# A change to a kernel

A Trainium2 kernel in Tile. Each change is traced through the code before it is run; then its result is given, and at the end why.

## The inputs

From the reference program:

~~~python
D_MODEL = 1024
BATCH = 1
SEQ = 256
DEPTH = 1
D_SSM = D_MODEL // 2
SSM_GROUP = 16
SSM_GROUPS = D_SSM // SSM_GROUP
SSM_STATE = 64
SSM_DT_MIN = 0.001
SSM_DT_MAX = 0.1
N_HEADS = 8
HEAD_DIM = 64
D_ATT = N_HEADS * HEAD_DIM
ROT_DIM = HEAD_DIM // 4
ROPE_THETA = 500000.0
MOBA_BLOCK = 256
MOBA_TOPK = 3
Q_CHUNK = 128
D_IN = D_SSM + 3 * D_ATT + 2 * D_MODEL
PEER_HEADS = 8
PEER_KEYS = 128
PEER_EXPERTS = PEER_KEYS * PEER_KEYS
PEER_QDIM = 256
PEER_HALF = PEER_QDIM // 2
PEER_TOPK = 16
PEER_CHUNK = 128
D_PLE = 256
EPS = 1e-6
NEG = -1e30
kernel_name = "hybrid_s5_moba_peer_block"
~~~

The reference program's inputs, by name, type and shape:

~~~text
x: float32 [1, 256, 1024]
p: float32 [1, 1, 256, 256]
positions: int32 [1, 256]
g_mix: float32 [1, 1024]
w_in: float32 [1, 1024, 4096]
ssm_log_dt: float32 [1, 32]
ssm_a_re: float32 [1, 32, 64]
ssm_a_im: float32 [1, 32, 64]
ssm_b_re: float32 [1, 32, 64, 16]
ssm_b_im: float32 [1, 32, 64, 16]
ssm_c_re: float32 [1, 32, 16, 64]
ssm_c_im: float32 [1, 32, 16, 64]
ssm_d: float32 [1, 512]
ssm_w_glu: float32 [1, 512, 512]
w_proj_ssm: float32 [1, 512, 1024]
w_proj_att: float32 [1, 512, 1024]
w_out: float32 [1, 1024, 1024]
g_ffn: float32 [1, 1024]
peer_w_q: float32 [1, 1024, 2048]
peer_keys1: float32 [1, 8, 128, 128]
peer_keys2: float32 [1, 8, 128, 128]
peer_u: float32 [1, 16384, 1024]
peer_v: float32 [1, 16384, 1024]
g_ple: float32 [1, 1024]
ple_w_gate: float32 [1, 1024, 1024]
ple_w_proj: float32 [1, 256, 1024]
g_final: float32 [1024]
~~~

## The kernel

This version passes the check below. Parts that the changes do not touch are left out, as marked.

~~~python
from contextlib import ExitStack
import numpy as np
import concourse.bass as bass
import concourse.tile as tile
from concourse import mybir
from concourse.masks import make_identity
from concourse._compat import with_exitstack
F32 = mybir.dt.float32
F32R = mybir.dt.float32r
F16 = mybir.dt.float16
BF16 = mybir.dt.bfloat16
I32 = mybir.dt.int32
U32 = mybir.dt.uint32
AF = mybir.ActivationFunctionType
ALU = mybir.AluOpType
AX = mybir.AxisListType
PSUM = bass.MemoryType.PSUM
P = 128
T = 256
NT = T // P
D = 1024
DC = D // P
EPS = 1e-6
NEG = -1e30
HD = 64
NH = 8
ROT = 16
NG = 16
NE = 128
TOPK = 16
NCAND = 50
PW = 1024
W0 = 64
ZEV = 'pool'
TAB_ACT = False
LEAD = 2
RMS_AT = 5
BW_AT = 6
TAB_AT = [1, 8, 16, 24]
X_AT = [7, 9, 12, 15, 18, 21, 24, 26]
Y_AT = [12, 14, 17, 20, 23, 26, 29, 31]
TURN_AT = [10, 14]
A_AT = [17, 20, 23, 26]
A_TURN = 2.5
A_OUT = 4
G_AT = [26.5, 31.5]
TAIL = 'ppgpgp'
NB = 8
TI = 4
NG_ = NB // TI
GSCALE = 2.0 ** 14
LO_P1 = 768
SEG = 4
QKV = 'CAA'
LO_U = [1024, 256, 256, 256]
LO_S1 = 1024
LO_S2 = 640
LO_V1 = 768
LO_V2 = 512
ADD1 = 'gpsimd'
ADD2 = 'vector'
LO_P2 = 512
LO_Q = 1024
LO_E = 384
S_LEAD = 2
V_LEAD = 2
LAST = 3
NS_POOL = 9
NQ = 4
PLAN2 = "ab0r123cd"
CAND_ROWS = [(0, 1, 16), (1, 1, 8), (2, 1, 5), (3, 1, 4), (4, 1, 3), (5, 3, 2), (8, 8, 1)]
SM = {}
_o = 0
for _n, _w in (("g_mix", 8), ("g_ffn", 8), ("g_ple", 8), ("g_final", 8), ("ssm_d", 4), ("a_re", 16),
               ("a_im", 16), ("log_dt", 16), ("b_re", 256), ("b_im", 256), ("c_re", 256), ("c_im", 256)):
    SM[_n] = (_o, _w)
    _o += _w
SMW = _o
@with_exitstack
def block_kernel(ctx, tc, xT_d, xn_d, small_d, pos_d, pT_d, w_in_d, glu_d, pssm_d, patt_d, wout_d, wq_d,
                 keys_d, u_d, v_d, gate_d, pproj_d, gfin_d, out_d, dbg=None):
    nc = tc.nc
    dbg = dbg or {}
    def dump(name, ap):
        if name in dbg:
            nc.sync.dma_start(dbg[name], ap)
    const = ctx.enter_context(tc.tile_pool(name="const", bufs=1))
    stream = ctx.enter_context(tc.tile_pool(name="stream", bufs=3))
    dram = ctx.enter_context(tc.tile_pool(name="dram", bufs=1, space=bass.MemoryType.DRAM))
    act = ctx.enter_context(tc.tile_pool(name="act", bufs=1))
    ident = const.tile([P, P], F32, name="ident")
    make_identity(nc, ident)
    ones = const.tile([P, P], F32, name="ones")
    nc.gpsimd.memset(ones, 1.0)
    mhalf = const.tile([P, NT], F32, name="mhalf")
    nc.gpsimd.memset(mhalf, -0.5)
    gains = const.tile([P, 36], F32, name="gains")
    nc.scalar.dma_start(gains, small_d[:, :36])
    posi = const.tile([P, NT], I32, name="posi")
    nc.gpsimd.dma_start(posi, pos_d)
    ssm_w = []
    def sm(n):
        o, w = SM[n]
        return gains[:, o:o + w] if o < 36 else ssm_w[0][:, o - 36:o - 36 + w]
    lo_cols = [LO_P1]
    def split(src, hi, lo, pool_cols=None):
        nc.scalar.activation(hi, src, AF.Copy)
        n = src.shape[-1]
        pc = n if pool_cols is None else pool_cols
        if pc > 0:
            nc.gpsimd.tensor_tensor(lo[:, :pc], src[:, :pc], hi.bitcast(F32)[:, :pc], ALU.subtract)
        if pc < n:
            nc.vector.tensor_tensor(lo[:, pc:], src[:, pc:], hi.bitcast(F32)[:, pc:], ALU.subtract)
    def fetch(src_d):
        nat = stream.tile([P, PW], F32, name="nat", bufs=3)
        nc.sync.dma_start(nat, src_d)
        return nat
    def piece(src_d, pool_cols=None, nat=None, at=None):
        if nat is None:
            nat = fetch(src_d)
        if at is None:
            hi = stream.tile([P, PW], F32R, name="whi")
            lo = stream.tile([P, PW], F32R, name="wlo")
        else:
            hi, lo = at
        split(nat, hi, lo, lo_cols[0] if pool_cols is None else pool_cols)
        return hi, lo
    def mm3(ps, pairs):
        n = len(pairs)
        for i, ((lh, ll), (rh, rl)) in enumerate(pairs):
            nc.tensor.matmul(ps, lh, rh, start=(i == 0), stop=False)
            nc.tensor.matmul(ps, lh, rl, start=False, stop=False)
        for i, ((lh, ll), (rh, rl)) in enumerate(pairs):
            nc.tensor.matmul(ps, ll, rh, start=False, stop=(i == n - 1))
    def mm_T(ps, pc, kc, nn, j, a):
        hi, lo = (z.rearrange("p (k n) -> p k n", k=kc) for z in pc)
        s = slice(j * P, (j + 1) * P)
        mm3(ps[:, :T], [((hi[:, k, s], lo[:, k, s]), (a[0][:, k, :], a[1][:, k, :])) for k in range(kc)])
    class Norm:
        def __init__(self, psp, tmp, src, tag, cb=3, eng=None):
            self.psp, self.tmp, self.src, self.tag, self.cb = psp, tmp, src, tag, cb
            self.eng = eng or nc.gpsimd
            if src is not None:
                self.ss = psp.tile([P, 512], F32, name="ss_" + tag, tag="C", bufs=cb)
        def add(self, sq, first, last):
            for t in range(NT):
                nc.tensor.matmul(self.ss[:, t:t + 1], sq[:, t * P:(t + 1) * P], ones[:, 0:1],
                                 start=first and t == 0, stop=last and t == NT - 1)
        def chunk(self, c):
            sq = self.tmp.tile([P, T], F32, name="sq" if c else "sqa")
            nc.scalar.activation(sq, self.src[:, c, :], AF.Square)
            if c == 0:
                self.acc = sq
            elif c < DC - 1:
                self.eng.tensor_tensor(self.acc, self.acc, sq, ALU.add)
            else:
                self.add(self.acc, True, False)
                self.add(sq, False, True)
        def rstd(self, r, rb=None):
            tmp = self.tmp
            with tc.high_priority():
                v = tmp.tile([P, NT], F32, name="rv")
                nc.vector.tensor_scalar(v, self.ss[:, :NT], 1.0 / D, EPS, ALU.mult, ALU.add)
                rs = tmp.tile([P, NT], F32, name="rs")
                nc.gpsimd.tensor_tensor(r, v, mhalf, ALU.pow)
                nc.vector.tensor_tensor(rs, r, r, ALU.mult)
                nc.vector.scalar_tensor_tensor(rs, rs, -0.5, v, ALU.mult, ALU.mult)
                nc.vector.scalar_tensor_tensor(r, rs, 1.5, r, ALU.add, ALU.mult)
                if rb is None:
                    return
                pb = self.psp.tile([P, 512], F32, name="rb_" + self.tag, tag="C", bufs=self.cb)
                for t in range(NT):
                    dg = tmp.tile([P, P], F32, name="dg")
                    nc.vector.tensor_scalar(dg, ident, r[:, t:t + 1], None, ALU.mult)
                    nc.tensor.matmul(pb[:, t * P:(t + 1) * P], ones, dg, start=True, stop=True)
                nc.vector.tensor_copy(rb, pb[:, :T])
    def gain_split(src, gname, hi, lo):
        g = sm(gname)
        for c in range(DC):
            nc.scalar.activation(hi[:, c, :], src[:, c, :], AF.Copy, scale=g[:, c:c + 1])
            nc.vector.scalar_tensor_tensor(lo[:, c, :], src[:, c, :], g[:, c:c + 1], hi[:, c, :].bitcast(F32),
                                           ALU.mult, ALU.subtract)
    def norm_split(tmp, src, rb, gname, hi, lo):
        g = sm(gname)
        for c in range(DC):
            n = tmp.tile([P, T], F32, name="nrm")
            nc.vector.scalar_tensor_tensor(n, src[:, c, :], g[:, c:c + 1], rb, ALU.mult, ALU.mult)
            nc.scalar.activation(hi[:, c, :], n, AF.Copy)
            (nc.gpsimd if c % NS_POOL == NS_POOL - 1 else nc.vector).tensor_tensor(
                lo[:, c, :], n, hi[:, c, :].bitcast(F32), ALU.subtract)
    def sincos(pool, shape, ang, tag):
        MAGIC = 12582912.0
        C1 = 6.28125
        C2 = float(np.float32(2 * np.pi - C1).view(np.int32) & -4096)
        C2 = float(np.array(int(np.float32(2 * np.pi - C1).view(np.int32)) & ~0xFFF, np.int32).view(np.float32))
        C3 = float(2 * np.pi - C1 - C2)
        k = pool.tile(shape, F32, name="k_" + tag)
        nc.vector.tensor_scalar(k, ang, 1.0 / (2 * np.pi), MAGIC, ALU.mult, ALU.add)
        nc.vector.tensor_scalar(k, k, MAGIC, None, ALU.subtract)
        r = pool.tile(shape, F32, name="r_" + tag)
        nc.vector.scalar_tensor_tensor(r, k, -C1, ang, ALU.mult, ALU.add)
        nc.vector.scalar_tensor_tensor(r, k, -C2, r, ALU.mult, ALU.add)
        nc.vector.scalar_tensor_tensor(r, k, -C3, r, ALU.mult, ALU.add)
        PI = float(np.nextafter(np.float32(np.pi), np.float32(0)))
        nc.vector.tensor_scalar(r, r, PI, -PI, ALU.min, ALU.max)
        s = pool.tile(shape, F32, name="s_" + tag)
        nc.scalar.activation(s, r, AF.Sin)
        c = pool.tile(shape, F32, name="c_" + tag)
        nc.vector.scalar_tensor_tensor(r, r, -1.0, r, ALU.mult, ALU.max)
        nc.vector.tensor_scalar(r, r, -1.0, float(np.pi / 2), ALU.mult, ALU.add)
        nc.scalar.activation(c, r, AF.Sin)
        return s, c
    h2 = (act.tile([P, DC, T], F32R, name="hhi"), act.tile([P, DC, T], F32R, name="hlo"))
    with ExitStack() as p1:
        ph1 = p1.enter_context(tc.tile_pool(name="ph1", bufs=1))
        tmp = p1.enter_context(tc.tile_pool(name="tmp", bufs=2))
        psp = p1.enter_context(tc.tile_pool(name="ps1", bufs=3, space=PSUM))
        def bank(tag, name):
            return psp.tile([P, 512], F32, name=name, tag=tag, bufs=2 if tag == "A" else 3)
        hT = h2
        first = stream.tile([P, PW], F32, name="nat", bufs=3)
        nc.sync.dma_start(first[:, :512], w_in_d[0][:, :512])
        xT = act.tile([P, DC, T], F32, name="xT", tag="x")
        for c in range(0, DC, 2):
            nc.sync.dma_start(xT[:, c:c + 2, :], xT_d[:, c:c + 2, :])
            if c == 2:
                nc.sync.dma_start(first[:, 512:], w_in_d[0][:, 512:])
        ahead = []
        def cut():
            if todo:
                src, pool_cols = todo.pop(0)
                ahead.append(piece(src, pool_cols))
        def take():
            while len(ahead) < LEAD + 1 and todo:
                cut()
            return ahead.pop(0)
        todo = [(w_in_d[i], LO_U[i] if i < 4 else LO_P1) for i in range(32)]
        for n, x in enumerate(TAIL):
            todo.append(((glu_d if x == "g" else patt_d)[TAIL[:n].count(x)], LO_P2))
        todo.pop(0)
        hi, lo = (stream.tile([P, PW], F32R, name=n) for n in ("whi", "wlo"))
        for h in range(2):
            hs = slice(h * 512, (h + 1) * 512)
            split(first[:, hs], hi[:, hs], lo[:, hs], LO_U[0] // 2)
        ahead.append((hi, lo))
        gain_split(xT, "g_mix", hT[0], hT[1])
        cut()
        u_s = ph1.tile([P, 4, T], F32, name="u_s")
        ups = [bank("AABB"[k], "up") for k in range(4)]
        rstd = ph1.tile([P, NT], F32, name="rstd")
        rbc = ph1.tile([P, T], F32, name="rbc")
        nm = Norm(psp, tmp, None, "mix")
        nm.ss = ph1.tile([P, NT], F32, name="ssx")
        ssq = ph1.tile([P, NT, SEG], F32, name="ssq")
        xn = ph1.tile([P, NT, D], F32, name="xn", tag="g0")
        nc.sync.dma_start(xn, xn_d)
        cut()
        w = D // SEG
        xs = ph1.tile([P, w], F32, name="xs", tag="g1")
        with tc.high_priority():
            for t in range(NT):
                for i in range(SEG):
                    nc.scalar.activation(xs, xn[:, t, i * w:(i + 1) * w], AF.Square, accum_out=ssq[:, t, i:i + 1])
            nc.vector.tensor_reduce(nm.ss, ssq, AX.X, ALU.add)
        s1 = p1.enter_context(tc.tile_pool(name="ssm_s", bufs=1))
        ssm_w.append(s1.tile([P, SMW - 36], F32, name="ssm_w"))
        nc.gpsimd.dma_start(ssm_w[0][:, :48], small_d[:, 36:84])
        nc.sync.dma_start(ssm_w[0][:, 48:], small_d[:, 84:])
        def st(name):
            return s1.tile([P, NG], F32, name=name)
# ... lines 271 to 293 left out
        bblk = ph1.tile([P, 2, NG, 2, 16], F32, name="bblk", tag="ys")
        cblk = s1.tile([P, 2, NG, 2, 16], F32, name="cblk")
# ... lines 296 to 301 left out
        mm = ph1.tile([P, 4, NG, 16], F32, name="mm", tag="yl")
# ... lines 303 to 315 left out
        bw = s1.tile([P, 2, 4, P], F32, name="bw")
        def in_matrix():
            for ri in range(2):
                ps = bank("C", "bwp")
                for k in range(4):
                    nc.tensor.transpose(ps[:, k * P:(k + 1) * P],
                                        bblk[:, ri, 4 * k:4 * k + 4].rearrange("p a b c -> p (a b c)"), ident)
                nc.vector.tensor_copy(bw[:, ri].rearrange("p a b -> p (a b)"), ps)
        MAGIC = 12582912.0
# ... lines 325 to 330 left out
        tii = s1.tile([P, T], I32, name="tii")
        nc.gpsimd.iota(tii, pattern=[[1, T]], base=0, channel_multiplier=0)
        tio = s1.tile([P, T], F32, name="tio")
        nc.vector.tensor_copy(tio, tii)
        hpi = s1.tile([P, 1], F32, name="hpi")
        nc.gpsimd.memset(hpi, float(np.pi / 2))
        ec = s1.tile([P, NG, T], F32, name="ec")
        es = s1.tile([P, NG, T], F32, name="es")
        def tables(k):
            km = s1.tile([P, 4, T], F32, name="km")
            an = s1.tile([P, 4, T], F32, name="an")
            ks = slice(4 * k, 4 * k + 4)
            for q in range(4):
                g = 4 * k + q
                if TAB_ACT:
                    nc.scalar.activation(km[:, q], tio, AF.Copy, bias=MAGIC, scale=fturn[:, g:g + 1])
                else:
                    nc.vector.tensor_scalar(km[:, q], tio, fturn[:, g:g + 1], MAGIC, ALU.mult, ALU.add)
            if TAB_ACT:
                nc.scalar.activation(km, km, AF.Copy, bias=-MAGIC)
            else:
                nc.vector.tensor_scalar(km, km, MAGIC, None, ALU.subtract)
            for q in range(4):
# ... lines 354 to 362 left out
        rp = p1.enter_context(tc.tile_pool(name="rope", bufs=1))
        posf = rp.tile([P, NT], F32, name="posf")
        nc.vector.tensor_copy(posf, posi)
        ang = rp.tile([P, NT, 8], F32, name="ang")
# ... lines 367 to 370 left out
        ssp = p1.enter_context(tc.tile_pool(name="ssm_p", bufs=2))
        gat = [ph1.tile([P, DC, T], F32, name=f"gat{i}", tag=f"g{i}") for i in range(2)]
        y_s = ph1.tile([P, 4, T], F32, name="y_s", tag="ys")
        yh = (ph1.tile([P, 4, T], F32R, name="yhi", tag="b4"), ph1.tile([P, 4, T], F32R, name="ylo", tag="yl"))
        pairs = {}
        def ssm_in(n):
            k, pr = n // 2, n % 2
            g0 = 2 * n
            wc = ssp.tile([P, 2, 2, T], F32, name="wc")
            ws = ssp.tile([P, 2, 2, T], F32, name="ws")
# ... lines 381 to 393 left out
            gt = ssp.tile([P, 2, 2, T], F32, name="gt", bufs=1)
# ... lines 395 to 421 left out
        qk = [ph1.tile([P, NT, 512], F32, name=f"qk{i}", tag=f"n{i}") for i in range(2)]
        v_sb = ph1.tile([P, NT, 512], F32, name="v_sb", tag="b4")
        qkT = ph1.tile([P, 2, 4, T], F32, name="qkT", tag="b8")
        nats = {}
        def nat_piece(w, i, hi, lo):
# ... lines 427 to 441 left out
            if i < 3:
                return
            dst = v_sb if w == 2 else qk[w]
            for t in range(NT):
                nc.scalar.activation(dst[:, t, :], acc[t], AF.Copy, scale=rstd[:, t:t + 1])
# ... lines 447 to 450 left out
            r1, r2, r3, r4 = (rp.tile([P, NT, NH, 8], F32, name=f"rt{i}") for i in range(4))
# ... lines 452 to 460 left out
        def turn(w):
            for t in range(NT):
                ps = bank("C", "qkTp")
                for m in range(4):
                    nc.tensor.transpose(ps[:, m * P:(m + 1) * P], qk[w][:, t, m * P:(m + 1) * P], ident)
                nc.scalar.activation(qkT[:, w, :, t * P:(t + 1) * P],
                                     ps.rearrange("p (m t) -> p m t", m=4), AF.Copy, scale=1.0 if w else HD ** -0.5)
        atp = p1.enter_context(tc.tile_pool(name="att_p", bufs=2))
        cmask = s1.tile([P, P], BF16, name="cmask")
        ident16 = s1.tile([P, P], BF16, name="ident16")
# ... lines 471 to 474 left out
        ath = [ph1.tile([P, 4, T], F32R, name=f"at{i}", tag=f"n{i}") for i in range(2)]
        heads = {}
        def att_scores(m):
            sc = atp.tile([P, 2, 3, P], F32, name="scs")
            mx = atp.tile([P, NT, 2], F32, name="mx")
            sm_ = atp.tile([P, NT, 2], F32, name="sum")
# ... lines 481 to 498 left out
        def att_turn(m):
            sc = heads[m]
            heads[m] = []
            for r in range(2):
                pt = bank("C", "ptp")
                for b in range(3):
                    nc.tensor.transpose(pt[:, b * P:(b + 1) * P], sc[:, r, b, :], ident)
                pts = atp.tile([P, 3 * P], F32, name="pts")
                nc.scalar.activation(pts, pt[:, :3 * P], AF.Copy)
                heads[m].append(pts)
        def att_out(m):
            po = bank("C", "po")
            for r in range(2):
                h = 2 * m + r
                pts = heads[m][r]
                o = po[64 * r:64 * r + 64]
                nc.tensor.matmul(o[:, :T], v_sb[:, 0, h * HD:(h + 1) * HD], pts[:, :T], start=True, stop=False,
                                 tile_position=(0, 64 * r))
                nc.tensor.matmul(o[:, P:T], v_sb[:, 1, h * HD:(h + 1) * HD], pts[:, T:], start=False, stop=True,
                                 tile_position=(0, 64 * r))
            nc.scalar.activation(ath[0][:, m, :], po[:, :T], AF.Copy)
            nc.vector.tensor_tensor(ath[1][:, m, :], po[:, :T], ath[0][:, m, :].bitcast(F32), ALU.subtract)
        def z_piece(n, pc):
            ab, c = n // DC, n % DC
            ps = bank("A", "zp")
            mm_T(ps, pc, 8, P, 0, hT)
            if ZEV == "pool":
                nc.scalar.activation(gat[ab][:, c, :], ps[:, :T], AF.Copy)
                nc.gpsimd.tensor_tensor(gat[ab][:, c, :], gat[ab][:, c, :], rbc, ALU.mult)
            else:
                nc.vector.tensor_tensor(gat[ab][:, c, :], ps[:, :T], rbc, ALU.mult)
            nc.scalar.activation(gat[ab][:, c, :], gat[ab][:, c, :], AF.Tanh, scale=0.5)
        def gelu(ks):
            for k in ks:
                nc.scalar.activation(y_s[:, k, :], y_s[:, k, :], AF.Gelu_apprx_tanh)
            for k in ks:
                nc.scalar.activation(yh[0][:, k, :], y_s[:, k, :], AF.Copy)
                nc.vector.tensor_tensor(yh[1][:, k, :], y_s[:, k, :], yh[0][:, k, :].bitcast(F32), ALU.subtract)
        sgl = ph1.tile([P, 4, T], F32, name="sgl", tag="b8")
        def glu_piece(i, pc):
            for j in range(2):
                ps = bank("A", "glp")
                mm_T(ps, pc, 4, 2 * P, j, yh)
                nc.scalar.activation(sgl[:, 2 * i + j, :], ps[:, :T], AF.Tanh, scale=0.5)
        def patt_piece(i, pc):
            for j in range(2):
                ps = bank("A", "pap")
                mm_T(ps, pc, 4, 2 * P, j, ath)
                c = 2 * i + j
                nc.vector.scalar_tensor_tensor(gat[1][:, c, :], gat[1][:, c, :], 1.0, ps[:, :T], ALU.add, ALU.mult)
        def u_out(k):
            nc.vector.tensor_tensor(u_s[:, k, :], ups[k][:, :T], rbc, ALU.mult)
        def rms():
            nm.rstd(rstd, rbc)
            for k in range(4):
                u_out(k)
# ... lines 555 to 571 left out
        with tc.manual_schedule(engines={mybir.EngineType.PE}):
            for n, x in enumerate("u" * 4 + "q" * 4 + "k" * 4 + "v" * 4 + "z" * 16 + TAIL):
                while steps and steps[0][0] <= n:
                    steps.pop(0)[1]()
                i = counts.get(x, 0)
                counts[x] = i + 1
                pc = take()
                if x == "u":
                    mm_T(ups[i], pc, 8, P, 0, hT)
                elif x in "qkv":
                    nat_piece("qkv".index(x), i, *pc)
                elif x == "z":
                    z_piece(i, pc)
                elif x == "g":
                    glu_piece(i, pc)
                else:
                    patt_piece(i, pc)
            assert not steps
        dump("qkT", qkT)
        dump("y_s", y_s)
        lo_cols[0] = LO_P2
        for k in range(4):
            nc.vector.scalar_tensor_tensor(sgl[:, k, :], sgl[:, k, :], 1.0, y_s[:, k, :], ALU.add, ALU.mult)
            nc.scalar.activation(yh[0][:, k, :], sgl[:, k, :], AF.Copy)
            nc.vector.tensor_tensor(yh[1][:, k, :], sgl[:, k, :], yh[0][:, k, :].bitcast(F32), ALU.subtract)
        for i in range(4):
            pc = piece(pssm_d[i])
            for j in range(2):
                ps = bank("A", "psp")
                mm_T(ps, pc, 4, 2 * P, j, yh)
                c = 2 * i + j
                nc.vector.scalar_tensor_tensor(gat[0][:, c, :], gat[0][:, c, :], 1.0, ps[:, :T], ALU.add, ALU.mult)
                nc.vector.scalar_tensor_tensor(gat[0][:, c, :], gat[0][:, c, :], 0.5, gat[1][:, c, :], ALU.mult, ALU.add)
                nc.scalar.activation(hT[0][:, c, :], gat[0][:, c, :], AF.Copy)
                nc.vector.tensor_tensor(hT[1][:, c, :], gat[0][:, c, :], hT[0][:, c, :].bitcast(F32), ALU.subtract)
        nm = Norm(psp, tmp, xT, "ffn")
        for c in range(DC):
            pc = piece(wout_d[c])
            ps = bank("A", "wop")
            mm_T(ps, pc, 8, P, 0, hT)
            nc.vector.scalar_tensor_tensor(xT[:, c, :], ps[:, :T], 0.5, xT[:, c, :], ALU.mult, ALU.add)
            nm.chunk(c)
        dump("x1T", xT)
        rst2 = ph1.tile([P, NT], F32, name="rst2", tag="rstd")
        rb2 = ph1.tile([P, T], F32, name="rb2", tag="rbc")
        pT = ph1.tile([P, 2, T], F32, name="pT", tag="b8")
        nc.sync.dma_start(pT, pT_d)
        ph = [ph1.tile([P, 2, T], F32R, name=f"ph{i}", tag=f"n{i}") for i in range(2)]
        nc.scalar.activation(ph[0], pT, AF.Copy)
        nc.vector.tensor_tensor(ph[1], pT, ph[0].bitcast(F32), ALU.subtract)
        lo_cols[0] = LO_Q
        e_n = ph1.tile([P, NT, D], F32, name="e_n", tag="g1")
        e_w = [piece(pproj_d[i]) for i in range(2)]
        def e_part(i, t):
            hi, lo = (z.rearrange("p (k n) -> p k n", k=2) for z in e_w[i])
            ts = slice(t * P, (t + 1) * P)
            ps = bank("C", "ep")
            mm3(ps, [((ph[0][:, k, ts], ph[1][:, k, ts]), (hi[:, k, :], lo[:, k, :])) for k in range(2)])
            nc.scalar.activation(e_n[:, t, i * 512:(i + 1) * 512], ps, AF.Copy)
        turned = []
        def x_part(t, h):
            ps = bank("AABB"[2 * t + h], "xnp")
            for i in range(4):
                nc.tensor.transpose(ps[:, i * P:(i + 1) * P], xT[:, 4 * h + i, t * P:(t + 1) * P], ident)
            turned.append(ps)
        plan = {"a": lambda: e_part(0, 0), "b": lambda: e_part(0, 1), "c": lambda: e_part(1, 0),
                "d": lambda: e_part(1, 1), "r": lambda: nm.rstd(rst2, rb2),
                "0": lambda: x_part(0, 0), "1": lambda: x_part(0, 1), "2": lambda: x_part(1, 0),
                "3": lambda: x_part(1, 1)}
        with tc.manual_schedule(engines={mybir.EngineType.PE}):
            for x in PLAN2:
                plan[x]()
        norm_split(tmp, xT, rb2, "g_ffn", h2[0], h2[1])
        e_d = dram.tile([P, NT, D], F32, name="e_d")
        nc.scalar.dma_start(e_d, e_n)
        x_n = act.tile([P, NT, D], F32, name="x_n", tag="x")
        for t in range(NT):
            for h in range(2):
                nc.scalar.activation(x_n[:, t, h * 512:(h + 1) * 512], turned[2 * t + h], AF.Copy)
    EW = NE - W0
    iot4 = const.tile([P, P, TI], F16, name="iot4")
    e1T = const.tile([P, T], F16, name="e1T")
    e2T = const.tile([P, T], F16, name="e2T")
    gTh = const.tile([P, T], F16, name="gTh")
    gTl = const.tile([P, T], F16, name="gTl")
    pg_s = ExitStack()
    psG = pg_s.enter_context(tc.tile_pool(name="psG", bufs=3, space=PSUM, reuse_waits="tile"))
    sa_s = ExitStack()
    sA = sa_s.enter_context(tc.tile_pool(name="sA", bufs=1, side="right", reuse_waits="tile"))
    SA = sA.tile([P, W0, T], F32, name="SA")
    ps_s = ExitStack()
    psX = ps_s.enter_context(tc.tile_pool(name="psX", bufs=2, space=PSUM, reuse_waits="tile"))
    psS = ps_s.enter_context(tc.tile_pool(name="psS", bufs=3, space=PSUM, reuse_waits="tile"))
    def s_slot(e2):
        return SA[:, e2, :] if e2 < W0 else SB[:, e2 - W0, :]
    def s_tile(e2):
        pc = piece(u_d[e2])
        ps = psS.tile([P, 512], F32, name="sp", tag="S")
        mm_T(ps, pc, 8, P, 0, h2)
        nc.scalar.activation(s_slot(e2), ps[:, :T], AF.Gelu_apprx_tanh)
    with tc.tile_pool(name="topk", bufs=1, reuse_waits="tile") as tk:
        q2 = tk.tile([P, 16, T], F32, name="q2")
        keys = tk.tile([P, 16, P], F32, name="keys")
        nc.scalar.dma_start(keys, keys_d)
        ioi = tk.tile([P, P], I32, name="ioi")
        nc.gpsimd.iota(ioi, pattern=[[1, P]], base=0, channel_multiplier=0)
        nc.vector.tensor_copy(iot4, ioi.unsqueeze(2).to_broadcast([P, P, TI]))
        iof = tk.tile([P, NCAND], F32, name="iof")
        nc.vector.tensor_copy(iof, ioi[:, :NCAND])
        for i in range(16):
            lo_cols[0] = LO_Q if i < NQ else LO_S1
            pc = piece(wq_d[i])
            ps = psS.tile([P, 512], F32, name="q2p", tag="S")
            mm_T(ps, pc, 8, P, 0, h2)
            nc.scalar.activation(q2[:, i, :], ps[:, :T], AF.Copy)
        for t in range(NT):
            ts = slice(t * P, (t + 1) * P)
            sc = tk.tile([P, 16, P], F32, name="sc")
            for i4 in range(4):
                ps = psX.tile([P, 512], F32, name="scp", tag="X")
                for i in range(4):
                    nc.tensor.matmul(ps[:, i * P:(i + 1) * P], q2[:, 4 * i4 + i, ts], keys[:, 4 * i4 + i, :],
                                     start=True, stop=True)
                nc.scalar.activation(sc[:, 4 * i4:4 * i4 + 4, :].rearrange("p a b -> p (a b)"), ps, AF.Copy)
            if t == 0:
                dump("sc0", sc)
            v1 = tk.tile([P, 16, TOPK], F32, name="v1")
            ix = tk.tile([P, 16, TOPK], U32, name="ix")
            s2 = tk.tile([P, P], F32, name="s2", bufs=2)
            for i in range(16):
                s2 = tk.tile([P, P], F32, name="s2", bufs=2)
                nc.vector.max(v1[:, i, 0:8], sc[:, i, :])
                nc.vector.match_replace(s2, v1[:, i, 0:8], sc[:, i, :], -3.0e38)
                nc.vector.max(v1[:, i, 8:16], s2)
                nc.vector.max_index(ix[:, i, 0:8], v1[:, i, 0:8], sc[:, i, :])
                nc.vector.max_index(ix[:, i, 8:16], v1[:, i, 8:16], s2)
            ixf = tk.tile([P, NH, 2, TOPK], F32, name="ixf")
            nc.vector.tensor_copy(ixf.rearrange("p h s k -> p (h s) k"), ix)
            nc.vector.tensor_scalar(ixf[:, :, 0, :], ixf[:, :, 0, :], 128.0, None, ALU.mult)
            vv = v1.rearrange("p (h s) k -> p h s k", s=2)
            cv = tk.tile([P, NH, NCAND], F32, name="cv")
            ce = tk.tile([P, NH, NCAND], F32, name="ce")
            for dst, src in ((cv, vv), (ce, ixf)):
                o = 0
                for i0, ni_, nj in CAND_ROWS:
                    n = ni_ * nj
                    if nj == 1:
                        nc.vector.tensor_tensor(dst[:, :, o:o + n], src[:, :, 0, i0:i0 + ni_],
                                                src[:, :, 1, 0:1].to_broadcast([P, NH, ni_]), ALU.add)
                    else:
                        for a in range(ni_):
                            nc.vector.tensor_tensor(dst[:, :, o + a * nj:o + (a + 1) * nj], src[:, :, 1, 0:nj],
                                                    src[:, :, 0, i0 + a:i0 + a + 1].to_broadcast([P, NH, nj]), ALU.add)
                    o += n
            tv = tk.tile([P, NH, TOPK], F32, name="tv")
            tp = tk.tile([P, NH, TOPK], U32, name="tp")
            for h in range(NH):
                c2 = tk.tile([P, NCAND], F32, name="c2", bufs=2)
                nc.vector.max(tv[:, h, 0:8], cv[:, h, :])
                nc.vector.match_replace(c2, tv[:, h, 0:8], cv[:, h, :], -3.0e38)
                nc.vector.max(tv[:, h, 8:16], c2)
                nc.vector.max_index(tp[:, h, 0:8], tv[:, h, 0:8], cv[:, h, :])
                nc.vector.max_index(tp[:, h, 8:16], tv[:, h, 8:16], c2)
            tpf = tk.tile([P, NH, TOPK], F32, name="tpf")
            nc.vector.tensor_copy(tpf, tp)
            code = tk.tile([P, NH, TOPK], F32, name="code")
            for h in range(NH):
                oh = tk.tile([P, TOPK, NCAND], F32, name="oh", bufs=2)
                nc.vector.tensor_tensor(oh, tpf[:, h, :].unsqueeze(2).to_broadcast([P, TOPK, NCAND]),
                                        iof.unsqueeze(1).to_broadcast([P, TOPK, NCAND]), ALU.is_equal)
                nc.vector.tensor_tensor(oh, oh, ce[:, h, :].unsqueeze(1).to_broadcast([P, TOPK, NCAND]), ALU.mult)
                nc.vector.tensor_reduce(code[:, h, :], oh, AX.X, ALU.add)
            ci = tk.tile([P, NH * TOPK], I32, name="ci")
            nc.vector.tensor_copy(ci, code.rearrange("p h k -> p (h k)"))
            c1 = tk.tile([P, NH * TOPK], I32, name="c1")
            c2i = tk.tile([P, NH * TOPK], I32, name="c2i")
            nc.vector.tensor_scalar(c1, ci, 7, None, ALU.logical_shift_right)
            nc.vector.tensor_scalar(c2i, ci, 127, None, ALU.bitwise_and)
            e1f = tk.tile([P, P], F32, name="e1f")
            e2f = tk.tile([P, P], F32, name="e2f")
            nc.vector.tensor_copy(e1f, c1)
            nc.vector.tensor_copy(e2f, c2i)
            gx = tk.tile([P, NH, TOPK], F32, name="gx")
            nc.vector.tensor_tensor(gx, tv, tv[:, :, 0:1].to_broadcast([P, NH, TOPK]), ALU.subtract)
            nc.scalar.activation(gx, gx, AF.Exp)
            gs = tk.tile([P, NH], F32, name="gs")
            nc.vector.tensor_reduce(gs, gx, AX.X, ALU.add)
            nc.vector.reciprocal(gs, gs)
            nc.vector.tensor_tensor(gx, gx, gs.unsqueeze(2).to_broadcast([P, NH, TOPK]), ALU.mult)
            if t == 0:
                dump("e1f", e1f)
                dump("e2f", e2f)
                dump("gx", gx)
            ps = psX.tile([P, 512], F32, name="tkT", tag="X")
            nc.tensor.transpose(ps[:, 0:P], e1f, ident)
            nc.tensor.transpose(ps[:, P:2 * P], e2f, ident)
            nc.tensor.transpose(ps[:, 2 * P:3 * P], gx.rearrange("p h k -> p (h k)"), ident)
            nc.vector.tensor_copy(e1T[:, ts], ps[:, 0:P])
            nc.vector.tensor_copy(e2T[:, ts], ps[:, P:2 * P])
            gsc = tk.tile([P, P], F32, name="gsc")
            nc.vector.tensor_scalar(gsc, ps[:, 2 * P:3 * P], GSCALE, None, ALU.mult)
            nc.vector.tensor_copy(gTh[:, ts], gsc)
            nc.vector.tensor_tensor(gTl[:, ts], gsc, gTh[:, ts], ALU.subtract)
        for e2 in range(W0):
            s_tile(e2)
    sb_s = ExitStack()
    sB = sb_s.enter_context(tc.tile_pool(name="sB", bufs=1, reuse_waits="tile"))
    SB = sB.tile([P, EW, T], F32, name="SB")
    ohp = sb_s.enter_context(tc.tile_pool(name="ohp", bufs=2))
    pe = [None]
    def in_turn():
        return tc.issue_after(pe[0].ins) if pe[0] is not None else ExitStack()
    def g_select(b, half):
        w = W0 if half == 0 else EW
        e0 = 0 if half == 0 else W0
        ts = slice(b * NB, (b + 1) * NB)
        def tok(x):
            return x[:, ts].rearrange("p (g b) -> p g b", b=TI)
        def over(x, n):
            return tok(x).unsqueeze(2).to_broadcast([P, NG_, n, TI])
        def idx(n0, n):
            return iot4[:, n0:n0 + n, :].unsqueeze(1).to_broadcast([P, NG_, n, TI])
        o1 = ohp.tile([P, NG_, P, TI], F16, name="o1")
        nc.vector.tensor_tensor(o1, idx(0, P), over(e1T, P), ALU.is_equal)
        oq = ohp.tile([P, NG_, w, TI], F16, name="oq")
        nc.vector.tensor_tensor(oq, idx(e0, w), over(e2T, w), ALU.is_equal)
        oh = ohp.tile([P, NG_, w, TI], F16, name="ohh")
        ol = ohp.tile([P, NG_, w, TI], F16, name="ohl")
        nc.vector.tensor_tensor(oh, oq, over(gTh, w), ALU.mult)
        nc.vector.tensor_tensor(ol, oq, over(gTl, w), ALU.mult)
        return o1, oh, ol
    def g_apply(b, half, sel):
        w = W0 if half == 0 else EW
        S_ = SA if half == 0 else SB
        ts = slice(b * NB, (b + 1) * NB)
        o1, oh, ol = sel
        ps = psG.tile([P, 512], F32, name="gps")
        pv = ps[:, :NB * w].rearrange("p (t e) -> p t e", t=NB)
        with in_turn():
            for i in range(NB):
                gi, ti = i // TI, i % TI
                nc.tensor.matmul(pv[:, i, :], o1[:, gi, :, ti], ol[:, gi, :, ti], start=True, stop=False)
                pe[0] = nc.tensor.matmul(pv[:, i, :], o1[:, gi, :, ti], oh[:, gi, :, ti], start=False, stop=True)
        sv = S_[:, :, ts]
        nc.vector.scalar_tensor_tensor(sv, pv.rearrange("p t e -> p e t"), 1.0 / GSCALE, sv, ALU.mult, ALU.mult)
    nb = T // NB
    gate = []
    jobs = [(b, half) for half in range(2) for b in range(nb)]
    sel = {0: g_select(*jobs[0])}
    def g_step(n):
        if n + 1 < len(jobs):
            sel[n + 1] = g_select(*jobs[n + 1])
        g_apply(*jobs[n], sel.pop(n))
    done = 0
    lo_cols[0] = LO_S2
    for e2 in range(W0, NE):
        s_tile(e2)
        want = min(nb, (e2 - W0 + 1) * nb // (EW - S_LEAD))
        while done < want:
            g_step(done)
            done += 1
    ps_s.close()
    with tc.tile_pool(name="psV", bufs=1, space=PSUM) as psV, tc.tile_pool(name="tmpV", bufs=2) as tmp:
        acc = [[psV.tile([P, 512], F32, name=f"va{t}{d}") for d in range(2)] for t in range(NT)]
        def v_weights(e2):
            lo_cols[0] = LO_V1 if e2 < W0 else LO_V2
            hi, lo = piece(v_d[e2])
            if e2 < NE - 1:
                gh = tmp.tile([P, T], F32R, name="gh")
                gl = tmp.tile([P, T], F32R, name="gl")
            else:
                ghl = ohp.tile([P, 2, T], F32R, name="ghl", tag="o1")
                gh, gl = ghl[:, 0], ghl[:, 1]
            nc.scalar.activation(gh, s_slot(e2), AF.Copy)
            nc.vector.tensor_tensor(gl, s_slot(e2), gh.bitcast(F32), ALU.subtract)
            return hi, lo, gh, gl
        def v_tile(e2, t, w, first_pass):
            hi, lo, gh, gl = w
            ts = slice(t * P, (t + 1) * P)
            for d in range(2):
                dsl = slice(d * 512, (d + 1) * 512)
                if first_pass:
                    nc.tensor.matmul(acc[t][d], gh[:, ts], hi[:, dsl], start=(e2 == 0), stop=False)
                    pe[0] = nc.tensor.matmul(acc[t][d], gl[:, ts], hi[:, dsl], start=False, stop=False)
                else:
                    pe[0] = nc.tensor.matmul(acc[t][d], gh[:, ts], lo[:, dsl], start=False, stop=(e2 == NE - 1))
        for e2 in range(NE - LAST):
            w = v_weights(e2)
            with in_turn():
                for first_pass in (True, False):
                    for t in range(NT):
                        v_tile(e2, t, w, first_pass)
            if e2 < W0:
                want = nb + min(nb, (e2 + 1) * nb // (W0 - V_LEAD))
                while done < want:
                    g_step(done)
                    done += 1
            if e2 == W0:
                sa_s.close()
                gE = ctx.enter_context(tc.tile_pool(name="gE", bufs=1, side="right", reuse_waits="tile"))
            if e2 >= W0 and (e2 - W0) % 7 == 3 and len(gate) < 8:
                c = len(gate)
                gate.append(piece(gate_d[c], LO_E, at=[gE.tile([P, PW], F32R, name=f"g{i}{c}") for i in "hl"]))
        assert len(gate) == 8
        ws = [v_weights(e2) for e2 in range(NE - LAST, NE)]
        for t in range(NT):
            with in_turn():
                for i, w in enumerate(ws):
                    for first_pass in (True, False):
                        v_tile(NE - LAST + i, t, w, first_pass)
            for d in range(2):
                dsl = slice(d * 512, (d + 1) * 512)
                nc.vector.tensor_tensor(x_n[:, t, dsl], x_n[:, t, dsl], acc[t][d], ALU.add)
    sb_s.close()
    pg_s.close()
    with tc.tile_pool(name="psE", bufs=2, space=PSUM, reuse_waits="tile") as psE, \
            tc.tile_pool(name="tmpE", bufs=2, reuse_waits="tile") as tmp, \
            tc.tile_pool(name="eE", bufs=1, reuse_waits="tile") as eE:
        e_n = eE.tile([P, NT, D], F32, name="e_n2")
        g_row = eE.tile([P, D], F32, name="g_row")
        nc.sync.dma_start(e_n, e_d)
        nc.scalar.dma_start(g_row, gfin_d.to_broadcast([P, D]))
        dump("x2", x_n)
        sq_s = eE.tile([P, 2 * NT, 2], F32, name="sq_s")
        def squares(t, h, i):
            junk = tmp.tile([P, 512], F32, name="junk")
            nc.scalar.activation(junk, x_n[:, t, h * 512:(h + 1) * 512], AF.Square, accum_out=sq_s[:, i, h:h + 1])
        def rms(i, r, half):
            with tc.high_priority():
                v = eE.tile([P, 1], F32, name=f"v{i}")
                rs = eE.tile([P, 1], F32, name=f"rs{i}")
                nc.vector.tensor_tensor(v, sq_s[:, i, 0:1], sq_s[:, i, 1:2], ALU.add)
                nc.vector.tensor_scalar(v, v, 1.0 / D, EPS, ALU.mult, ALU.add)
                nc.gpsimd.tensor_tensor(r, v, mhalf[:, 0:1], ALU.pow)
                nc.vector.tensor_tensor(rs, r, r, ALU.mult)
                nc.vector.scalar_tensor_tensor(rs, rs, -0.5, v, ALU.mult, ALU.mult)
                nc.vector.scalar_tensor_tensor(r, rs, 1.5, r, ALU.add, ALU.mult)
                if half:
                    nc.vector.tensor_scalar(r, r, 0.5, None, ALU.mult)
        r_all = eE.tile([P, 2 * NT], F32, name="r_all")
        gp = sm("g_ple")
        for t in range(NT):
            ts = slice(t * P, (t + 1) * P)
            for h in range(2):
                ps = psE.tile([P, 512], F32, name="x2T", tag="X")
                for i in range(4):
                    c = 4 * h + i
                    nc.tensor.transpose(ps[:, i * P:(i + 1) * P], x_n[:, t, c * P:(c + 1) * P], ident)
                for i in range(4):
                    c = 4 * h + i
                    pc = ps[:, i * P:(i + 1) * P]
                    nc.scalar.activation(h2[0][:, c, ts], pc, AF.Copy, scale=gp[:, c:c + 1])
                    nc.vector.scalar_tensor_tensor(h2[1][:, c, ts], pc, gp[:, c:c + 1],
                                                   h2[0][:, c, ts].bitcast(F32), ALU.mult, ALU.subtract)
            for h in range(2):
                squares(t, h, t)
            rms(t, r_all[:, t:t + 1], True)
        for t in range(NT):
            ts = slice(t * P, (t + 1) * P)
            r2 = r_all[:, NT + t:NT + t + 1]
            for h in range(2):
                hs = slice(h * 512, (h + 1) * 512)
                ps = psE.tile([P, 512], F32, name="gp", tag="A", bufs=4)
                pairs = []
                for q in range(4):
                    hi, lo = (z.rearrange("p (k n) -> p k n", k=2) for z in gate[4 * h + q])
                    pairs += [((h2[0][:, 2 * q + k, ts], h2[1][:, 2 * q + k, ts]), (hi[:, k, :], lo[:, k, :]))
                              for k in range(2)]
                mm3(ps, pairs)
                sg = tmp.tile([P, 512], F32, name="sg")
                nc.scalar.activation(sg, ps, AF.Tanh, scale=r_all[:, t:t + 1])
                nc.vector.scalar_tensor_tensor(sg, sg, 1.0, e_n[:, t, hs], ALU.add, ALU.mult)
                nc.vector.scalar_tensor_tensor(x_n[:, t, hs], sg, 0.5, x_n[:, t, hs], ALU.mult, ALU.add)
                squares(t, h, NT + t)
                (nc.gpsimd if h == 0 else nc.vector).tensor_tensor(x_n[:, t, hs], x_n[:, t, hs], g_row[:, hs], ALU.mult)
            rms(NT + t, r2, False)
            for h in range(2):
                hs = slice(h * 512, (h + 1) * 512)
                o = eE.tile([P, 512], F32, name=f"o{t}{h}")
                if h:
                    nc.scalar.activation(o, x_n[:, t, hs], AF.Copy, scale=r2)
                else:
                    nc.vector.tensor_scalar(o, x_n[:, t, hs], r2, None, ALU.mult)
                (nc.scalar if h else nc.sync).dma_start(out_d[:, t, hs], o)
def layout(inputs):
    f = {k: np.asarray(v) for k, v in inputs.items()}
    def pieces(w, kc, nn):
        n = w.shape[1]
        return w.reshape(kc, P, n // nn, nn).transpose(2, 1, 0, 3).reshape(n // nn, P, kc * nn)
    def chunked(w):
        return w.reshape(4, 2, P, 512).transpose(0, 2, 1, 3).reshape(4, P, PW)
    def cols(g):
        return g.reshape(-1, P).T
    w = f["w_in"][0]
    w_in = np.concatenate([pieces(w[:, :512], 8, P), chunked(w[:, 512:1024]), chunked(w[:, 1024:1536]),
                           chunked(w[:, 1536:2048]), pieces(w[:, 2048:3072], 8, P), pieces(w[:, 3072:], 8, P)])
    def grp(a):
        return a.reshape(NG, 2, 64).transpose(1, 2, 0).reshape(P, NG)
    def bmat(b):
        return b.reshape(NG, 2, 64, 16).transpose(1, 2, 0, 3).reshape(P, NG * 16)
    sml = [cols(f["g_mix"][0]), cols(f["g_ffn"][0]), cols(f["g_ple"][0]), cols(f["g_final"]), cols(f["ssm_d"][0]),
           grp(f["ssm_a_re"][0]), grp(f["ssm_a_im"][0]), grp(np.repeat(f["ssm_log_dt"][0][:, None], 64, 1)),
           bmat(f["ssm_b_re"][0]), bmat(f["ssm_b_im"][0]),
           bmat(f["ssm_c_re"][0].transpose(0, 2, 1)), bmat(f["ssm_c_im"][0].transpose(0, 2, 1))]
    k12 = np.stack([f["peer_keys1"][0], f["peer_keys2"][0]], 1)
# ... lines 977 to 996 left out
def kernel(**inputs):
# ... lines 998 to 1001 left out
    for name, a in layout(inputs).items():
        arrays[f"in_{name}"] = a
        args.append(nc.dram_tensor(f"in_{name}", a.shape, mybir.dt.from_np(a.dtype), kind="ExternalInput").ap())
    args.append(nc.dram_tensor("out_0", (P, NT, D), F32, kind="ExternalOutput").ap())
# ... lines 1006 to 1011 left out
~~~

## The check

Each version is built for the chip and then run in the instruction-level simulator with its race detector on. The run must end, and the outputs must be finite and agree with the reference within bounds. A version can fail by a data race, a semaphore race, a deadlock, NaN or inf, wrong values, a read of memory that it has not written, or a refusal by the build. The simulator fills memory that was never written with NaN and refuses most reads of bytes that still belong to an earlier tile. Tile gives a tile its slot at its first write; tiles of one tag take their slots in the order in which the code first writes them, while other ready work may be reordered; a deadlock over slots is found when the kernel is built.

## Change 1, to the kernel above

~~~diff
--- before.py
+++ after.py
@@ -64,9 +64,9 @@
 LO_E = 384
 S_LEAD = 2
 V_LEAD = 2
-LAST = 3
+LAST = 4
 NS_POOL = 9
-NQ = 4
+NQ = 16
 PLAN2 = "ab0r123cd"
 CAND_ROWS = [(0, 1, 16), (1, 1, 8), (2, 1, 5), (3, 1, 4), (4, 1, 3), (5, 3, 2), (8, 8, 1)]
 SM = {}
~~~

### Trace

1. The diff, line by line.
 - `LAST = 3` becomes `LAST = 4`. This moves the bound of `for e2 in range(NE - LAST)` from 125 to 124, and makes `ws` hold four weight sets (e2 = 124 to 127). It touches stream tags `nat`, `whi` and `wlo`, `tmpV` tags `gh` and `gl`, `ohp` tag `o1`, and the four PSUM accumulators `acc`.
 - `NQ = 4` becomes `NQ = 16`. This changes the branch in `lo_cols[0] = LO_Q if i < NQ else LO_S1` for the 16 `wq_d` pieces.

2. NQ. Does the split point move? `LO_Q = 1024` and `LO_S1 = 1024`, so trips i = 0, 3, 4 and 15 set 1024 both before and after. In `split`, n = 1024 and pc = 1024, so the whole subtraction stays on gpsimd. After the loop `lo_cols[0]` is 1024 as before, which the first 64 `s_tile` calls use. The generated instructions are identical, so this hunk changes nothing.

3. The main V loop with bound 124. The trips are e2 = 0 to 123. At e2 = 0 the first matmul has `start=(e2 == 0)`. At e2 = 64 `sa_s.close()` runs and `gE` opens. The gate condition `(e2 - W0) % 7 == 3` holds at e2 = 67, 74, 81, 88, 95, 102, 109 and 116, which is eight trips, the last below 124. `assert len(gate) == 8` therefore holds. The g steps finish at e2 = 61, where (61 + 1) * 32 // 62 = 32. None of these is disturbed.

4. Arithmetic of the tail. `ws` covers 124, 125, 126 and 127. `v_tile(NE - LAST + i, ...)` passes 124 + i, so i = 3 gives 127 and `stop=(e2 == NE - 1)` falls on the last set. Each e2 is accumulated once for each t, so the sums would be complete.

5. Slots for the tail weights. `piece(v_d[e2])` is called without `at`, so it takes `whi` and `wlo` from `stream`, which was opened with `bufs=3`. `v_weights` takes `gh` and `gl` from `tmpV` with `bufs=2` when `e2 < NE - 1`; only e2 = 127 uses `ghl` in `ohp` tag `o1`. Demand with LAST = 3 was three `whi`, three `wlo`, two `gh` and two `gl`, which exactly fits. With LAST = 4 it is four `whi` and `wlo` (124 to 127) against three slots, and three `gh` and `gl` (124, 125, 126) against two.

6. Can 124's slots be freed before the later sets are written? A slot frees only after every accessor of its tile. The `gh` and `hi` tiles of 124 are read in both trips of `for t in range(NT)`: by t = 0 through `gh[:, 0:128]` and by t = 1 through `gh[:, 128:256]`. The t = 1 reads come in the second trip. So `gh` for 126 needs 124's t = 1 matmuls finished, and `whi` for 127 needs the same.

7. Could the scheduler run t = 1's matmuls for 124 early? They write `acc[1]`, other banks than `acc[0]`, so data alone would allow it. However, the t = 1 trip enters `with in_turn():`, and `pe[0]` at that point is the last matmul of t = 0, namely set 127, d = 1, second pass. `tc.issue_after(pe[0].ins)` gives each t = 1 matmul an edge behind that instruction on the tensor engine. The t = 1 reads of 124 must therefore issue after t = 0's reads of 126 and 127.

8. Closing the chain. The t = 0 matmul for 126 reads `gh` of 126. That `gh` is written by `nc.scalar.activation(gh, s_slot(e2), AF.Copy)`, which needs one of two `gh` slots, held by 124 and 125. Releasing 124's slot needs 124's t = 1 matmuls, and these are ordered behind the last t = 0 matmul, which also reads set 127. That matmul needs `hi` of 127, whose slot is 124's `whi`, held for the same t = 1 reads. The cycle stands through `gh`/`gl` and again through `whi`/`wlo`.

9. Is there any escape through another slot? First writes within a tag follow code order, so 124 and 125 come before 126; with `bufs=2` there is no slot beyond their two for 126 to take, and `ghl` serves only 127. `nat` is released by its split and takes no part in the cycle.

10. Weighing. The NQ hunk is inert, and the loop bounds and accumulation flags are consistent. The slot cycle in the final V block does not depend on schedule and is a deadlock over slots, which is found while the kernel is built, before any value is computed. No earlier fault was met. The forecast is a deadlock.

Verdict before the run: it deadlocks (chance of passing: 3 in 100).

### Result

The version deadlocked.

~~~text
DeadlockException: Deadlock detected!
Tile gh_12455 (needed by I-12457, InstActivation from kernel.py::845) is waiting for a slot of tag 'gh' (without tag= or offset=, a tile's tag is its name) of pool 'tmpV' (bufs=2); all of that tag's slots are held by gh_12433, gh_12444.
Tile whi_12461 (needed by I-12463, InstActivation from kernel.py::107) is waiting for a slot of tag 'whi' (without tag= or offset=, a tile's tag is its name) of pool 'stream' (bufs=3); all of that tag's slots are held by whi_12428, whi_12439, whi_12450.
If the tiles on a line above must be live at the same time, raise bufs= for their tag or give some of them another tag.
  line 1006, in kernel: with tile.TileContext(nc, schedule_with_timeline_sim=True) as tc:
~~~

## Trying a fix

Steps 5 to 8 already found this fault. The message's `gh_12455` is set 126, waiting in `tmpV` (bufs=2) on 124 and 125; `whi_12461` is set 127, waiting in `stream` (bufs=3) on 124 to 126. Four sets need storage live together, `wlo` and `gl` included; idle `o1` and `nat` slots can supply it.

~~~diff
--- before.py
+++ after.py
@@ -836,6 +836,7 @@
         def v_weights(e2):
             lo_cols[0] = LO_V1 if e2 < W0 else LO_V2
-            hi, lo = piece(v_d[e2])
-            if e2 < NE - 1:
+            at = None if e2 < NE - 1 else [stream.tile([P, PW], F32R, name=n, tag="nat", bufs=3) for n in ("vhi", "vlo")]
+            hi, lo = piece(v_d[e2], at=at)
+            if e2 < NE - 2:
                 gh = tmp.tile([P, T], F32R, name="gh")
                 gl = tmp.tile([P, T], F32R, name="gl")
~~~

Sets 126 and 127 take the two `o1` slots, free after the last g step and exactly 2048 bytes each. Set 127's halves join its own `nat` source, filling three `nat` slots once the earlier splits finish; `whi` and `wlo` then hold only 124 to 126. No pool grows, so space cannot overflow. The narrow point is `nat`, with no spare slot, but nothing fetches through it afterwards. Values are unchanged, so a pass is likely. Chance of passing: 91 in 100.

The patched version passed the check.

The run confirms that four tail sets fit with `LAST = 4` kept and that the values agree; the patched version was not run on a chip. The patch cures the fault. In the build of the last set, `vhi` and `vlo` wait for the splits of 125 and 126 to release their `nat` slots. `NQ` stays at 16, with no effect on the program.

## Why change 1 failed

The rule, from the message and the code: tiles that must be live at once must not outnumber their tag's slots. With `LAST = 3` the same block was protected by an exact fit: three `whi` and `wlo` sets in three slots, two `gh` and `gl` in two, and the last set's pair in `ghl`. The message names the waits; the closing edge through `in_turn` comes from the code.

On a chip. The build stops while the instructions are being ordered, so no program exists and nothing reaches a chip.

The trace in hindsight. The forecast was right. Step 5 decided it with the count, step 7 supplied the edge and step 8 closed the cycle. Step 3 is false in one detail: `(e2 - W0) % 7 == 3` holds at e2 = 123 too, inside the 124 trips, and it is `len(gate) < 8` that stops the count at eight; nothing else rests on it. Step 8 is short in one place: the last t = 0 matmul is a second-pass one and reads `lo` of 127, so it needs `hi` of 127 through the split that makes `lo` from `hi`; the cycle stands. Step 9 holds for the failing version, where the code sends no other tail tile to another tag. Step 9 also saw that `nat` is outside the cycle, and the patched version passes by using its slots and the second `o1` slot. No step rested on left-out lines.

To carry over. When a constant sets how many tile sets are built before a loop that reads every set in each of its ordered trips, count the sets per tag against `bufs`, including any set diverted to another tag.
